# A change to a kernel

A Trainium2 kernel in raw Bass. Each change is traced through the code before it is run; then its result is given, and at the end why.

## The inputs

From the reference program:

~~~python
D_MODEL = 1024
BATCH = 1
SEQ = 1024
DEPTH = 1
DEC_BATCH = 8
DEC_SEQ = 8
PAST_LEN = 4096
PAGE_SIZE = 128
HEAD_DIM = 64
MIX_WIDTH = D_MODEL
RWKV_WIDTH = MIX_WIDTH // 2
ATTN_WIDTH = MIX_WIDTH - RWKV_WIDTH
RWKV_HEADS = RWKV_WIDTH // HEAD_DIM
ATTN_HEADS = ATTN_WIDTH // HEAD_DIM
DECAY_LORA = 32
AAA_LORA = 32
GATE_LORA = 96
RWKV_PROJ = 3 * RWKV_WIDTH + DECAY_LORA + AAA_LORA + GATE_LORA
IN_PROJ = RWKV_PROJ + 3 * ATTN_WIDTH
DILATED = ((128, 1), (512, 4), (2048, 16))
WIN_MAX = 2048
ROPE_THETA = 10000.0
N_GROUPS = 4
EXPERTS_PER_GROUP = 8
N_EXPERTS = N_GROUPS * EXPERTS_PER_GROUP
TOP_K_INNER = 2
EXPERT_FF = 256
PLE_DIM = 256
RMS_EPS = 1e-6
LNX_EPS = 1e-5 * HEAD_DIM
NEG_INF = -1e30
kernel_name = 'hymba_rwkv7_dilated_hmoe_step'
~~~

The reference program's inputs, by name, type and shape:

~~~text
x_prompt: float32 [1, 1024, 1024]
x_sample: float32 [8, 8, 1024]
cache_k_win: float32 [1, 8, 2048, 8, 64]
cache_v_win: float32 [1, 8, 2048, 8, 64]
state_wkv: float32 [1, 8, 8, 64, 64]
state_shift: float32 [1, 8, 1696]
p_prompt: float32 [1, 1, 1024, 256]
p_sample: float32 [1, 8, 8, 256]
norm_mix: float32 [1, 1024]
w_in: float32 [1, 1024, 3232]
mu_shift: float32 [1, 1696]
decay_w0: float32 [1, 512]
decay_w2: float32 [1, 32, 512]
iclr_a0: float32 [1, 512]
iclr_a2: float32 [1, 32, 512]
gate_g2: float32 [1, 96, 512]
k_k: float32 [1, 512]
k_a: float32 [1, 512]
r_k: float32 [1, 8, 64]
lnx_w: float32 [1, 512]
lnx_b: float32 [1, 512]
attn_out_norm: float32 [1, 512]
w_out: float32 [1, 1024, 1024]
norm_ffn: float32 [1, 1024]
router_group_w: float32 [1, 1024, 4]
router_group_b: float32 [1, 4]
router_expert_w: float32 [1, 1024, 32]
router_expert_b: float32 [1, 32]
expert_w_gate: float32 [1, 32, 1024, 256]
expert_w_up: float32 [1, 32, 1024, 256]
expert_w_down: float32 [1, 32, 256, 1024]
norm_ple: float32 [1, 1024]
ple_gate_w: float32 [1, 1024, 1024]
ple_proj: float32 [1, 256, 1024]
norm_final: float32 [1024]
~~~

## The kernel

This version passes the check below. Parts that the changes do not touch are left out, as marked.

~~~python
import numpy as np
import concourse.bass as bass
from concourse import mybir
from contextlib import ExitStack
D = 1024
KD = D // 128
S = 1024
NB, NT = 8, 8
TS = NB * NT
T = S + TS
CW = 64
NC = S // CW
NCH = NC + 1
# ... lines 14 to 19 left out
TT = 9
CHUNKS = [(0, 352), (352, 352), (704, 384)]
LOGC = float(np.exp(np.float64(-0.5)))
# ... lines 23 to 29 left out
PC = {}
# ... lines 31 to 36 left out
PCN = _at
def dyn(ap, i):
    return ap[:, bass.ds(i, 1)]
def shift_out(act, bank, n, raw, out, rest):
    a, w = CHUNKS[n]
    prompt = min(w, S - a)
    act.activation(out[:, a:a + w], bank[:, 0:w], ACT.Copy, scale=rest)
    return raw_out(act, bank, n, raw)
def shift_in(dve, raw, edge, ends, ends_ready, out, mu):
    rp, rs = raw[:, 0:S + 1], raw[:, S + 1:].rearrange("p (b t) -> p b t", b=NB)
    os_ = out[:, S:T].rearrange("p (b t) -> p b t", b=NB)
    dve.tensor_copy(rs[:, :, 0:1], edge.unsqueeze(2))
    dve.tensor_copy(ends.unsqueeze(2), rs[:, :, NT:NT + 1]).then_inc(ends_ready, 1)
    dve.scalar_tensor_tensor(out=out[:, 0:S], in0=rp[:, 0:S], scalar=mu, in1=out[:, 0:S], op0=ALU.mult, op1=ALU.add)
    dve.drain()
    return dve.scalar_tensor_tensor(out=os_, in0=rs[:, :, 0:NT], scalar=mu, in1=os_, op0=ALU.mult, op1=ALU.add)
def raw_out(act, bank, n, raw, rows=128):
# ... lines 54 to 60 left out
def inputs(nc, g):
    with ExitStack() as ctx:
        sb = lambda n, s: ctx.enter_context(nc.sbuf_tensor(n, s, f32))
        sem = g.sems["inputs"].__getitem__
        bank = g.bank
# ... lines 66 to 71 left out
        rows = (128, 32)
        x_in = [sem(f"x{i}") for i in range(6)]
        squared, summed, stripped, spread, meaned, rooted, normed, w_in, done, evac, tail, tail_evac, first, mixed, mixed_b, params = (
            sem(n) for n in NAMES["inputs"][6:])
        with nc.Block() as block:
# ... lines 77 to 118 left out
                def out(n):
                    act.wait_ge(done, n + 1)
                    raw_out(act, bank[3 + n], n, raw[0]).then_inc(evac, 1)
# ... lines 122 to 145 left out
            def _(pe):
# ... lines 147 to 159 left out
                def lora(n, ks):
                    a, w = CHUNKS[n]
                    for k in ks:
                        pe.wait_ge(normed, KD * n + k + 1)
                        mm = pe.matmul(bank[3 + n][:, 0:w], wl[:, k, 0:128], g.uT[:, k, a:a + w], start=(k == 0), stop=(k == KD - 1))
                        if k == KD - 1:
                            mm.then_inc(done, 1)
                def keys(n, ks):
                    a, w = CHUNKS[n]
                    for k in ks:
                        mm = pe.matmul(bank[n][:, 0:w], g.w3[:, 128 * (KD + k):128 * (KD + k) + 128], g.uT[:, k, a:a + w], start=(k == 0), stop=(k == KD - 1))
                        if k == KD - 1:
                            mm.then_inc(g.sems["early"]["k_mm"], 1)
# ... lines 173 to 243 left out
def rwkv(nc, g):
    with ExitStack() as ctx:
        sb = lambda n, s: ctx.enter_context(nc.sbuf_tensor(n, s, f32))
# ... lines 247 to 253 left out
        k, kk, v, tmp, lw, icl = (g.mixed[:, a:a + T] for a in range(3 * T, 9 * T, T))
        cum, cumb = sb("cum", [128, T]), sb("cumb", [128, T])
        bon = [sb(f"bon{i}", [128, T]) for i in range(2)]
        ar, bk = sb("ar", [128, NCH, 2, CW]), sb("bk", [128, NCH, 2, CW])
# ... lines 258 to 269 left out
        chunk_gain, seq_gain = sb("chunk_gain", [128, 2, NC]), sb("seq_gain", [128, 2, NB])
        bank = g.bank
        flat = lambda x: x.rearrange("p c t -> p (c t)")
        c3 = lambda x: x.rearrange("p (c t) -> p c t", c=NCH)
        gain, gain_before, gain_inv = cum, cumb, lw
# ... lines 275 to 280 left out
        key_rows, key_spread = flat(bv[:, :, :])[0:2 * TT, 0:128], tmp
        SPANS = ((0, 512), (512, 512), (1024, T - 1024))
        PARTS3 = ((0, 320), (320, 384), (704, 384))
# ... lines 284 to 304 left out
        at = {z: x for x, z in enumerate(SLOTS)}
# ... lines 306 to 310 left out
        CENTER, NORM_SPREAD, KEY_SPREAD = (7, 2, 3), (7, 2, 3), (2, 3, 7)
        center_bank = lambda j, n: bank[(7, 1, 0)[n] if j == J - 1 else CENTER[n]]
        param = lambda name, j: g.prm[:, PC[name] + j:PC[name] + j + 1]
        before = lambda j: j - 1 if j >= 1 else None
        after = lambda j: j + 1 if j + 1 < J else None
        def jobs(j):
            found = []
            if after(j) is not None:
                found += [(q, 0, j + 1) for q in "wa"]
                if j >= 0:
                    found += [("k", 0, j + 1)]
# ... lines 322 to 328 stand in the diff
                found += [("g", n, j - 1) for n in range(3)]
            if j == J - 1:
                found += [("q", 2, None)] + [("h", n, None) for n in range(3)]
# ... lines 332 to 338 stand in the diff
        def wait_made(engine, j, x):
            engine.wait_ge(s["b_slot"], NS * j + x + 1)
        def wait_read(engine, j, x):
            engine.wait_ge(free[x % 2], USES * j + x // 2 + 1)
        with nc.Block() as block:
            @block.sync
            def _(sp):
                def load_w3(q, j):
                    sp.dma_start(w3[:, KIND[q], :, :], g.d_wrkv[j, KIND[q]]).then_inc(s["w3_" + q], 16)
                def load_wwa(j):
                    sp.dma_start(wwa[j % 2][:, :], g.d_w2a2[:, 128 * j:128 * j + 128]).then_inc(wwa_in[j % 2], 16)
# ... lines 350 to 353 left out
                def spread_rows(rows, out, made, n, stored, landed):
                    sp.wait_ge(s[made], n)
                    sp.dma_start(g.rows[:, :, :].rearrange("h a t -> (h a) t"), rows).then_inc(s[stored], 16)
# ... lines 357 to 362 left out
                def next_w3(q, j):
                    if j + 1 < J:
                        sp.wait_ge(s[q + "_mm"], 3 * j + 3)
# ... lines 366 to 371 left out
                for j in range(-1, J + 1):
                    jn, jp = after(j), before(j)
                    if j == J:
                        sp.wait_ge(s["a_rkr"], J)
# ... lines 376 to 379 left out
                        sp.wait_ge(s["c_sev"], (NC + 1) * (J - 1) + NB + 4)
                    if jp is not None:
                        sp.wait_ge(s["c_sev"], (NC + 1) * (jp + 1))
                        sp.dma_start(g.o_pwkv[128 * jp:128 * jp + 128, :], st[:, NC % 2, :]).then_inc(g.c_outs, 16)
# ... lines 384 to 404 left out
                    if jn == J - 1:
                        for q in "rkv":
                            sp.wait_ge(s[q + "_mm"], 3 * J)
# ... lines 408 to 415 left out
            def _(pe):
                def head_sums(of, out):
                    for tt in range(TT):
                        n = rows_of(tt)
                        mm = pe.matmul(out[0:n, 2 * tt:2 * tt + 2], of[:, 128 * tt:128 * tt + n], g.headsel[:, :], start=True, stop=True)
                    return mm
                def sums_in_rows(of, out):
                    order = (0, TT - 1) + tuple(range(1, TT - 1))
                    for tt in order:
                        n = rows_of(tt)
                        mm = pe.matmul(out[0:2 * TT, 0:n], strip[:, TT - 1 - tt:3 * TT - 1 - tt], of[:, 128 * tt:128 * tt + n],
                                       start=(tt == order[0]), stop=(tt == order[-1]))
                    return mm
                def spread(of, out, part):
                    for tt in range(4 * part, min(4 * part + 4, TT)):
                        n = rows_of(tt)
                        for h in range(2):
                            mm = pe.matmul(out[E * h:E * h + E, 128 * (tt % 4):128 * (tt % 4) + n],
                                           of[0:n, 2 * tt + h:2 * tt + h + 1].broadcast_to([n, E]), g.ident[0:n, 0:n], start=True, stop=True)
                    return mm
                def project(q, n, p, out, rows):
                    a, w = CHUNKS[n]
                    for kd in rows:
                        mm = pe.matmul(out[:, 0:w], w3[:, KIND[q], kd, :], g.uT[:, kd, a:a + w], start=(kd == 0), stop=(kd == KD - 1))
                    if rows[-1] == KD - 1:
                        mm.then_inc(s[q + "_mm"], 1)
                def job(j, q, n, rows=range(KD)):
                    todo = jobs(j)
                    i = [z[:2] for z in todo].index((q, n))
                    p = todo[i][2]
                    a, w = CHUNKS[n]
                    out = bank[4 + i % 3]
                    if rows[0] == 0 and i >= 3:
                        qb, nb, pb = todo[i - 3]
                        if pb is None:
                            pe.wait_ge(s["t_ev"], nb + 1)
                        else:
                            pe.wait_ge(s[qb + "_ev"], 3 * pb + nb + 1)
                    elif rows[0] == 0 and j == J:
                        pe.wait_ge(s["t_ev"], 6)
                    if q in "wa":
                        at_ = slice(0, 32) if q == "w" else slice(32, 64)
                        pe.matmul(out[:, 0:w], wwa[p % 2][at_, :], g.tw[at_, a:a + w], start=True, stop=True).then_inc(s[q + "_mm"], 1)
                    elif q == "g":
                        if n == 0:
                            pe.wait_ge(wg_in[p % 2], 16 * (p // 2 + 1))
                        pe.matmul(out[:, 0:w], wg2[p % 2][:, :], g.sg[:, a:a + w], start=True, stop=True).then_inc(s["g_mm"], 1)
                    else:
                        if n == 0 and rows[0] == 0:
                            pe.wait_ge(s["w3_" + q], 16 * (p + 1))
                        project(q, n, p, out, rows)
# ... lines 467 to 485 left out
                def slot(j, x):
# ... lines 487 to 515 left out
                    elif z[0] == "start":
                        pe.wait_ge(s0_in[j % 2], 16 * (j // 2 + 1))
                        pe.wait_ge(s["a_ar1"], j + 1)
# ... lines 519 to 526 left out
                    elif z[0] == "bonus":
                        a, w = CHUNKS[z[1]]
                        pe.wait_ge(s["a_rkr"], j + 1)
                        mm = pe.matmul(out[:, 0:w], g.headones[:, :], tmp[:, a:a + w], start=True, stop=True)
                    elif z[0] == "gm":
                        pe.wait_ge(s["a_bk"], j + 1)
# ... lines 533 to 553 left out
                    else:
# ... lines 555 to 557 left out
                        for c in range(c0, c0 + m):
                            for hh in range(2):
                                o = (c - c0) * CW
                                if z[0] == "turned":
                                    mm = pe.matmul(out[hs(hh), o:o + CW], ar[hs(hh), c, 0, :], g.ident[hs(hh), hs(hh)], start=True, stop=True)
                                else:
                                    mm = pe.matmul(out[hs(hh), o:o + CW], wt[hs(hh), c, :], xa[j % 2][hs(hh), xs(hh, c), :], start=True, stop=True)
                    mm.then_inc(s["b_slot"], made)
                halves = (range(0, 4), range(4, 8))
                def first_jobs(j):
                    jn = after(j)
# ... lines 569 to 574 stand in the diff
                    def group(n):
                        if 0 <= j < J:
                            slot(j, 2 * n)
# ... lines 578 to 581 left out
                            attention_part(2 * KD + n - 10)
                    if 0 <= j < J:
# ... lines 584 to 593 stand in the diff
                            job(j, "a", n)
                        group(n)
# ... lines 596 to 602 stand in the diff
                            pe.wait_ge(s["d_sq"], 3 * jp + 3)
                            pe.wait_ge(s["d_in"], jp + 1)
                            (sums_in_rows if own and ahead else head_sums)(squares, bank[3]).then_inc(s["d_var"], 1)
                    if behind and not ahead:
                        pe.wait_ge(s["d_rec"], jp + 1)
                        for part in range(3):
                            spread(stat, bank[NORM_SPREAD[part]], part).then_inc(s["d_bc"], 1)
                    for n in range(6):
                        if ahead:
                            job(j, "r", n // 2, halves[n % 2])
                        if behind and n == 1:
                            for i in range(3):
                                job(j, "g", i)
# ... lines 616 to 626 stand in the diff
                        group(15 + n)
                    group(19)
                def products_am(j):
                    pe.wait_ge(s["a_k"], j + 1)
                    pe.wait_ge(s["r_ev"], 3 * j + 3)
# ... lines 632 to 667 left out
                def step_u(j, c):
# ... lines 669 to 671 left out
                    if c < NC:
                        pe.wait_ge(s["c_sev"], (NC + 1) * j + c + 1)
# ... lines 674 to 681 left out
                    if c == NC:
                        pe.wait_ge(s["c_sev"], (NC + 1) * (j + 1))
# ... lines 684 to 705 left out
                def inverse_and_steps(j):
# ... lines 707 to 722 left out
                    pe.wait_ge(s["a_query"], jp + 1)
# ... lines 724 to 753 left out
                    pe.wait_ge(s["c_um"], jp + 1)
                    pe.wait_ge(s["c_yev"], 2 * (jp + 1))
# ... lines 756 to 763 stand in the diff
            @block.scalar
            def _(act):
                def shift_out(j, q, n, b):
                    a, w = CHUNKS[n]
                    prompt = min(w, S - a)
                    col = J * KIND[q] + j
                    act.wait_ge(s[q + "_mm"], 3 * j + n + 1)
                    act.activation(OUT[q][:, a:a + w], b[:, 0:w], ACT.Copy, scale=rest[:, col:col + 1])
                    end = act.activation(RAW[q][:, 1 + a:1 + a + prompt], b[:, 0:prompt], ACT.Copy)
                    if prompt < w:
                        rs = RAW[q][:, S + 1:].rearrange("p (b t) -> p b t", b=NB)
                        end = act.activation(rs[:, :, 1:NT + 1], b[:, prompt:w].rearrange("p (b t) -> p b t", b=NB), ACT.Copy)
                    end.then_inc(s[q + "_ev"], 1)
                def attention_out(m):
                    i, n = m // 3, m % 3
# ... lines 779 to 793 stand in the diff
                        x = at[z]
                        b = bank[x % 2]
# ... lines 796 to 809 left out
                        else:
# ... lines 811 to 813 left out
                            end = act.activation((bv if z[0] == "bv" else wt)[:, c0:c0 + m, :], b[:, 0:m * CW].rearrange("p (c x) -> p c x", c=m), ACT.Copy)
                        end.then_inc(free[x % 2], 1)
                    def query_out():
                        act.wait_ge(s["a_ar1"], j + 1)
                        act.activation(query[:, :, :], ar[:, :, 1, :], ACT.Copy).then_inc(s["a_query"], 1)
# ... lines 819 to 825 stand in the diff
                        act.wait_ge(s["a_v"], jn)
# ... lines 827 to 834 stand in the diff
                        side(("turn",))
                    if j == J - 1:
                        act.wait_ge(s["a_rkr"], J)
                        attention_out(0)
                    if behind:
                        if jp:
                            act.wait_ge(g.rw_out, 16 * jp)
                        for n, (a, w) in enumerate(CHUNKS):
# ... lines 843 to 852 left out
                    if ahead:
                        act.wait_ge(s["a_cum"], jn + 1)
                        act.activation(gain_before[:, :], cumb[:, :], ACT.Exp, scale=-LOGC)
                        out("k", 1)
                    if behind:
                        act.wait_ge(s["d_eps"], jp + 1)
                        rows = norm_rows if ahead else stat[:, :]
                        act.activation(rows, rows, ACT.Sqrt).then_inc(s["d_root"], 1)
# ... lines 861 to 863 left out
                    if ahead:
# ... lines 865 to 867 left out
                        act.activation(gain[:, :], cum[:, :], ACT.Exp, scale=-LOGC).then_inc(s["a_exp"], 1)
                        act.wait_ge(s["a_kk"], jn + 1)
                        if behind:
                            act.wait_ge(s["n_stored"], 16 * (jp + 1))
                        act.activation(tmp[:, :], kk[:, :], ACT.Square).then_inc(s["a_sq"], 1)
# ... lines 873 to 876 left out
                    if own:
                        side(("bk", 2))
# ... lines 879 to 886 stand in the diff
                        out("r", 1)
                    if own:
                        side(("bk", 3))
# ... lines 890 to 892 left out
                    if own:
                        side(("turned", 2))
# ... lines 895 to 903 stand in the diff
                            act.wait_ge(s["d_bcx"], jp + 1)
                        if ahead:
# ... lines 906 to 927 left out
                def steps(j):
# ... lines 929 to 934 left out
                    for c in range(NCH):
                        act.wait_ge(s["c_u"], NCH * j + c + 1)
                        act.activation(uv[0:64, c, :, :], g.banks[0:64, 0:2, 0:E], ACT.Copy).then_inc(s["c_uev"], 1)
                        if c < NC:
                            act.activation(faded[:, :], st[:, c % 2, :], ACT.Copy, scale=chunk_gain[:, j % 2, c:c + 1]).then_inc(s["c_faded"], 1)
                        parts(1)
                        if c < NC and c % 8 == 7:
                            act.wait_ge(s["c_y"], NCH * j + c + 1)
                            act.activation(yT[:, (c - 7) * CW:(c + 1) * CW], bank[3][:, :], ACT.Copy).then_inc(s["c_yev"], 1)
                        if j == J - 1 and c in (4, 9):
                            attention_out(3 + c // 9)
                        parts(1)
                    act.wait_ge(s["c_y"], NCH * (j + 1))
# ... lines 948 to 955 stand in the diff
                    else:
                        for h in range(PARTS):
                            inverse_turned(0, h)
                    between(j)
            @block.vector
            def _(dve):
                def br(m, n):
                    return m.unsqueeze(1).broadcast_to([128, n, m.shape[-1]])
                def b3(b, m):
                    return b[:, 0:m * CW].rearrange("p (c t) -> p c t", c=m)
                def shift_in(j, q, part):
                    a, w = PARTS3[part]
                    w = min(w, S - a)
                    raw, out, mu = RAW[q], OUT[q], param(MU[q], j)
                    dve.wait_ge(s[q + "_ev"], 3 * j + part + 1)
                    if part == 2:
                        rs = raw[:, S + 1:].rearrange("p (b t) -> p b t", b=NB)
                        dve.tensor_copy(rs[:, :, 0:1], g.edges[:, J * KIND[q] + j, :].unsqueeze(2))
                        dve.tensor_copy(g.ends[:, J * KIND[q] + j, :], raw[:, S::NT + 1]).then_inc(s["ends"], 1)
                    end = dve.scalar_tensor_tensor(out=out[:, a:a + w], in0=raw[:, a:a + w], scalar=mu, in1=out[:, a:a + w], op0=ALU.mult, op1=ALU.add)
                    if part == 2:
                        dve.drain()
                        os_ = out[:, S:T].rearrange("p (b t) -> p b t", b=NB)
                        end = dve.scalar_tensor_tensor(out=os_, in0=rs[:, :, 0:NT], scalar=mu, in1=os_, op0=ALU.mult, op1=ALU.add)
                    return end
                def scan(j, n):
                    a, w = PARTS3[n]
                    dve.wait_ge(s["w_ev"], 3 * j + n + 1)
                    dve.tensor_tensor_scan(cum[:, a:a + w], g.keep[:, a:a + w], lw[:, a:a + w], 0.0, ALU.mult, ALU.add)
                def decay(j):
                    dve.drain()
# ... lines 987 to 993 stand in the diff
                    dve.drain()
# ... lines 995 to 1001 stand in the diff
                    def pairs(q):
                        x = at[("gm", q)]
                        c0, c1 = 4 * q, min(4 * q + 4, NCH)
                        wait_made(dve, j, x)
                        for hh in range(2):
                            dve.tensor_tensor(gm[:, c0:c1, hh, :], bank[hh][:, 0:128 * (c1 - c0)].rearrange("p (c x) -> p c x", c=c1 - c0),
                                              br(g.m_pair[:, 0 if c1 <= NC else 1, :], c1 - c0), ALU.mult).then_inc(free[hh], 1)
# ... lines 1009 to 1018 left out
                    if own:
# ... lines 1020 to 1028 left out
                        if ahead:
                            scan(jn, 0)
                        for n, (a, w) in enumerate(CHUNKS):
# ... lines 1032 to 1039 stand in the diff
                    if own:
                        pairs(0)
                    if ahead:
                        decay(jn)
                        keys(jn, 0)
                    if own:
# ... lines 1046 to 1056 left out
                    if behind:
                        dve.wait_ge(s["d_root"], jp + 1)
                        rows = norm_rows if ahead else stat[:, :]
                        dve.reciprocal(rows, rows).then_inc(s["d_rec"], 1)
# ... lines 1061 to 1076 left out
                    if behind:
                        dve.drain()
                        dve.scalar_tensor_tensor(out=cen, in0=cen, scalar=param("lnx_b", jp), in1=bon[jp % 2][:, :], op0=ALU.add, op1=ALU.add)
                    if behind:
                        dve.drain()
                        for n, (a, w) in enumerate(CHUNKS):
                            dve.wait_ge(s["g_mm"], 3 * jp + n + 1)
# ... lines 1084 to 1116 stand in the diff
                        shift_in(jn, "r", 2)
# ... lines 1118 to 1138 stand in the diff
                    for sub in range(2):
                        dve.wait_ge(s["b_am"], 2 * j + sub + 1)
# ... lines 1141 to 1159 left out
                def inverse_and_steps(j):
# ... lines 1161 to 1170 left out
                    if j < J:
                        first_parts(j)
                        shift_in(j, "v", 2).then_inc(s["a_v"], 1)
# ... lines 1174 to 1177 left out
                    for c in range(NCH):
                        parts(1)
                        if c < NC:
                            dve.wait_ge(s["c_s"], (NC + 1) * jp + c + 1)
                            dve.wait_ge(s["c_faded"], NC * jp + c + 1)
# ... lines 1183 to 1192 left out
                    dve.wait_ge(s["c_s"], (NC + 1) * (jp + 1))
                    dve.tensor_tensor(sn[:, :, :], bank[3][:, :].rearrange("p (b e) -> p b e", b=NB), s0[jp % 2][:, :, :], ALU.add)
                    dve.drain()
                    dve.tensor_tensor(sn[:, :, :], sn[:, :, :], seq_gain[:, jp % 2, :].unsqueeze(2).broadcast_to([128, NB, E]), ALU.mult).then_inc(s["d_in"], 1)
# ... lines 1197 to 1201 left out
                for h in range(2):
                    dve.memset(strip[hs(h), TT * (h + 1) - 1:TT * (h + 1)], 1.0)
# ... lines 1204 to 1210 stand in the diff
SCALE = E ** -0.5
NSEL = 1280
KB = NSEL // 128
def attention(nc, g):
    with ExitStack() as ctx:
        sb = lambda n, s: ctx.enter_context(nc.sbuf_tensor(n, s, f32))
        bank = g.bank
# ... lines 1218 to 1256 left out
        at = {}
# ... lines 1258 to 1265 left out
        with nc.Block() as block:
# ... lines 1267 to 1311 left out
            def _(pe):
                def project(j):
                    if j:
                        pe.wait_ge(s["q_w"], 16 * j)
                    else:
                        pe.wait_ge(g.qkv_in, 16)
                    for i in range(2 if j else 0):
                        for n, (a, w) in enumerate(CHUNKS):
                            if i and n:
                                pe.wait_ge(free[n - 1], uses(n - 1) * j)
                            for k in range(KD):
                                mm = pe.matmul(bank[QK[i][n]][:, 0:w], w3[:, k, i, :], g.uT[:, k, a:a + w], start=(k == 0), stop=(k == KD - 1))
                            mm.then_inc(s["q_mm"], 1)
                    if j:
                        pe.wait_ge(s["s_oev"], 2 * j)
                    value_tiles(j, 0, (0, 1, 2, 3))
                    if j == 0:
                        value_tiles(j, 2, (4, 5, 6))
                def value_tiles(j, p, tiles):
                    t0, m, b = VJ[p]
                    for t in tiles:
                        rows = min(128, T - 128 * t)
# ... lines 1334 to 1385 left out
                def spread(j, half):
                    x, = at["spread", half]
                    pe.wait_ge(s["s_rt"], 8 * j + 4 * half + 4)
                    wait_slot_free(pe, j, x)
                    for q in range(4):
                        for hh in range(2):
                            u = 8 * half + 2 * q + hh
                            mm = pe.matmul(bank[x % 2][hs(hh), 128 * q:128 * q + 128], rtotal[:, u:u + 1].broadcast_to([128, E]), g.ident[:, :],
                                           start=True, stop=True)
                    mm.then_inc(s["s_slot"], 1)
# ... lines 1396 to 1477 left out
            def _(act):
# ... lines 1479 to 1481 left out
                for j in range(J):
# ... lines 1483 to 1493 left out
                    def values_out(p):
                        t0, m, b = VJ[p]
                        act.wait_ge(s["v_mm"], v_count(j, p))
                        rows = min(128, T - 128 * t0)
# ... lines 1498 to 1540 left out
            def _(dve):
# ... lines 1542 to 1619 left out
                def normalise(j, half):
# ... lines 1621 to 1623 left out
                    cols = slice(512 * half, 512 * half + 512)
# ... lines 1625 to 1665 left out
G, EPG, NE, FF = 4, 8, 32, 256
# ... lines 1667 to 1685 left out
WSIZE = 2 * KD * FF + 2 * D
def rows_of(t):
    return min(128, T - 128 * t)
def split_weights(x):
    gate, up, down = x[:, 0:KD * FF], x[:, KD * FF:2 * KD * FF], x[:, 2 * KD * FF:WSIZE]
    cols = lambda v: v.rearrange("p (k f) -> p k f", k=KD)
# ... lines 1692 to 1699 left out
    at = bass.ds(e, 1)
# ... lines 1701 to 1704 left out
def feed_forward(nc, g):
    with ExitStack() as ctx:
        sb = lambda n, s, d=f32: ctx.enter_context(nc.sbuf_tensor(n, s, d))
        bank = g.bank
        wo = g.wo
        w0, w1, w3 = g.w01[:, 0:WSIZE], g.w01[:, WSIZE:2 * WSIZE], sb("we3", [128, WSIZE])
        weights = [split_weights(x) for x in (w0, w1, g.cache[:, 0:WSIZE], w3[:, :])]
        gain, junk = w1[:, 0:D], w1[:, D:2 * D]
# ... lines 1713 to 1716 left out
        at = 2 * D + 2 * T
# ... lines 1718 to 1754 left out
        with nc.Block() as block:
# ... lines 1756 to 1808 left out
            def _(pe):
                def project(t, parts=(0, 1)):
# ... lines 1811 to 2031 left out
            def _(dve):
# ... lines 2033 to 2041 left out
                def added(t):
                    r = rows_of(t)
                    part = lambda n, i: bank[2 * n + i][:, :] if t < TT - 1 else bank[2 * n][TS * i:TS * i + TS, :]
                    for i in range(2):
                        cols = slice(512 * i, 512 * i + 512)
# ... lines 2047 to 2049 left out
                    for i in range(2):
                        cols = slice(512 * i, 512 * i + 512)
# ... lines 2052 to 2235 left out
def later_passes(nc, g):
    with ExitStack() as ctx:
        sb = lambda n, s, d=f32: ctx.enter_context(nc.sbuf_tensor(n, s, d))
        bank = g.bank
# ... lines 2240 to 2343 left out
                    dve.tensor_copy(row[:, :, :], local[:, :, :]).then_inc(s["rows"], 1)
# ... lines 2345 to 2362 left out
def finish(nc, g):
    with ExitStack() as ctx:
        sb = lambda n, s: ctx.enter_context(nc.sbuf_tensor(n, s, f32))
        sem = g.sems["finish"].__getitem__
        bank = g.bank
# ... lines 2368 to 2377 left out
        with nc.Block() as block:
# ... lines 2379 to 2474 left out
            def _(act):
# ... lines 2476 to 2482 left out
                for t in range(TT):
# ... lines 2484 to 2489 left out
                    for i in range(2):
                        gate = bank[4 + 2 * (t % 2) + i][:, :] if t < TT - 1 else bank[4 + 2 * (t % 2)][TS * i:TS * i + TS, :]
# ... lines 2492 to 2498 left out
def masks():
# ... lines 2500 to 2522 left out
    own = np.arange(TS)[None, :]
# ... lines 2524 to 2535 left out
def lay_out(i):
    a = {k: np.asarray(v) for k, v in i.items()}
    x = np.concatenate([a["x_prompt"].reshape(S, D), a["x_sample"].reshape(TS, D)], 0)
    cols = np.zeros((128, PCN), np.float32)
    def put(name, v):
        k = -(-v.size // 128)
        for n in range(k):
            part = v[128 * n:128 * n + 128]
# ... lines 2544 to 2597 left out
def build(nc, g):
    with ExitStack() as ctx:
        sb = lambda n, s, d=f32: ctx.enter_context(nc.sbuf_tensor(n, s, d))
        g.banks = ctx.enter_context(nc.psum_tensor("banks", [128, 8, 512], f32))
        g.bank = [g.banks[:, i, :] for i in range(8)]
# ... lines 2603 to 2618 left out
        g.rows = nc.dram_tensor("head_rows", (2, TT, 128), f32, kind="Internal").ap()
# ... lines 2620 to 2688 left out
~~~

## The check

Each version is built for the chip and then run in the instruction-level simulator with its race detector on. The run must end, and the outputs must be finite and agree with the reference within bounds. A version can fail by a data race, a semaphore race, a deadlock, NaN or inf, wrong values, a read of memory that it has not written, or a refusal by the build. The simulator fills memory that was never written with NaN and refuses most reads of bytes that still belong to an earlier tile.

## Change 1, to the kernel above

~~~diff
--- before.py
+++ after.py
@@ -322,7 +322,7 @@
                 found += [(q, n, j + 1) for n in (1, 2) for q in "wa"]
                 if j >= 0:
                     found += [("k", n, j + 1) for n in (1, 2)]
-                found += [("r", 0, j + 1)]
+                found += [("r", 0, j + 1)] if j >= 0 else []
             if j == J - 1:
                 found += [("q", 0, None), ("q", 1, None)]
             if before(j) is not None:
@@ -332,7 +332,7 @@
             if after(j) is not None:
                 found += [("r", n, j + 1) for n in (1, 2)] + [("v", n, j + 1) for n in range(2)]
             return found
-        job_bank = lambda j, q, n: n if (j, q) == (-1, "k") else next(4 + i % 3 for i, z in enumerate(jobs(j)) if z[:2] == (q, n))
+        job_bank = lambda j, q, n: n if (j, q) == (-1, "k") else 3 if (j, q, n) == (-1, "r", 0) else next(4 + i % 3 for i, z in enumerate(jobs(j)) if z[:2] == (q, n))
         s = g.sems["rwkv"] | g.sems["early"]
         free = (s["b_free0"], s["b_free1"])
         wwa_in, wg_in, s0_in = (s["wwa_in0"], s["wwa_in1"]), (s["wg_in0"], s["wg_in1"]), (s["s0_in0"], s["s0_in1"])
@@ -569,6 +569,27 @@
                     pe.wait_ge(wwa_in[jn % 2], 16 * (jn // 2 + 1))
                     job(j, "w", 0)
                     job(j, "a", 0)
+                def opening():
+                    def first_r(rows):
+                        pe.wait_ge(s["w3_r"], 16)
+                        project("r", 0, 0, bank[job_bank(-1, "r", 0)], rows)
+                    pe.wait_ge(wwa_in[0], 16)
+                    for n, rows in enumerate((range(0, 3), range(3, 6), range(6, KD))):
+                        job(-1, "w", n)
+                        job(-1, "a", n)
+                        first_r(rows)
+                    job(-1, "r", 1)
+                    pe.wait_ge(s["a_sq"], 1)
+                    head_sums(tmp, bank[7]).then_inc(s["a_ss"], 1)
+                    job(-1, "r", 2, halves[0])
+                    pe.wait_ge(s["r_ev"], 1)
+                    pe.wait_ge(s["k_ev"], 3)
+                    pe.wait_ge(s["a_rec"], 1)
+                    for part in range(3):
+                        spread(kstat, bank[KEY_SPREAD[part]], part).then_inc(s["a_nb"], 1)
+                    job(-1, "r", 2, halves[1])
+                    job(-1, "v", 0)
+                    job(-1, "v", 1)
                 def between(j):
                     jn, jp = after(j), before(j)
                     ahead, behind, own = jn is not None, jp is not None, 0 <= j < J
@@ -584,10 +605,9 @@
                         pe.wait_ge(s["b_xev"], PER["x"] * (j + 1))
                         pe.wait_ge(s["b_tev"], PER["t"] * (j + 1))
                         pe.wait_ge(s["v_ev"], 3 * j + 3)
-                    if ahead and j <= 0:
+                    if j == 0:
                         first_jobs(j)
-                        if j == 0:
-                            job(j, "k", 0)
+                        job(j, "k", 0)
                     for n in range(3):
                         if ahead and n:
                             job(j, "w", n)
@@ -596,7 +616,7 @@
                     if behind and ahead or j == J - 1:
                         centers(jp)
                     for n in range(6):
-                        if ahead and j >= 0 and n >= 2:
+                        if ahead and n >= 2:
                             job(j, "k", n // 2, halves[n % 2])
                         group(3 + n)
                         if behind and n == 3:
@@ -616,11 +636,7 @@
                         group(9 + n)
                         if ahead and n == 1:
                             pe.wait_ge(s["a_sq"], jn + 1)
-                            (sums_in_rows if own and ahead else head_sums)(tmp, bank[7]).then_inc(s["a_ss"], 1)
-                        if ahead and not own and n == 3:
-                            pe.wait_ge(s["a_rec"], jn + 1)
-                            for part in range(3):
-                                spread(kstat, bank[KEY_SPREAD[part]], part).then_inc(s["a_nb"], 1)
+                            sums_in_rows(tmp, bank[7]).then_inc(s["a_ss"], 1)
                     for n in range(4):
                         if ahead:
                             job(j, "v", n // 2, halves[n % 2])
@@ -756,8 +772,7 @@
                     for hh in range(2):
                         mm = pe.matmul(bank[3][hs(hh), :], bkt[:, NC, hh, :], uvm[:, hh, :, :], start=True, stop=True)
                     mm.then_inc(s["c_s"], 1)
-                pe.wait_ge(s["ready"], 1)
-                between(-1)
+                opening()
                 for j in range(J + 1):
                     inverse_and_steps(j)
                     between(j)
@@ -779,15 +794,40 @@
                     a, w = CHUNKS[n]
                     act.wait_ge(s["t_mm"], m + 1)
                     act.activation((g.qr, g.kr)[i][:, a:a + w], bank[job_bank(J - 1, "qh"[i], n)][:, 0:w], ACT.Copy).then_inc(s["t_ev"], 1)
+                def lora(j, n):
+                    a, w = CHUNKS[n]
+                    for q in "wa":
+                        act.wait_ge(s[q + "_mm"], 3 * (j + 1) + n + 1)
+                        act.activation((lw if q == "w" else icl)[:, a:a + w], bank[job_bank(j, q, n)][:, 0:w], ACT.Sigmoid,
+                                       bias=param("w0" if q == "w" else "a0", j + 1)).then_inc(s[q + "_ev"], 1)
+                def opening():
+                    def out(q, n):
+                        shift_out(0, q, n, bank[job_bank(-1, q, n)])
+                    lora(-1, 0)
+                    act.wait_ge(s["ready"], 1)
+                    out("k", 0)
+                    lora(-1, 1)
+                    out("k", 1)
+                    lora(-1, 2)
+                    out("k", 2)
+                    out("r", 0)
+                    act.wait_ge(s["a_kk"], 1)
+                    act.activation(tmp[:, :], kk[:, :], ACT.Square).then_inc(s["a_sq"], 1)
+                    out("r", 1)
+                    act.wait_ge(s["a_max"], 1)
+                    act.activation(kstat[:, :], kstat[:, :], ACT.Sqrt).then_inc(s["a_root"], 1)
+                    act.wait_ge(s["a_cum"], 1)
+                    act.activation(gain_before[:, :], cumb[:, :], ACT.Exp, scale=-LOGC)
+                    act.activation(gain_inv[:, :], cum[:, :], ACT.Exp, scale=LOGC)
+                    act.drain()
+                    act.activation(gain[:, :], cum[:, :], ACT.Exp, scale=-LOGC).then_inc(s["a_exp"], 1)
+                    out("r", 2)
+                    out("v", 0)
+                    out("v", 1)
+                    shift_out(0, "v", 2, bank[0])
                 def between(j):
                     jn, jp = after(j), before(j)
                     ahead, behind, own = jn is not None, jp is not None, 0 <= j < J
-                    def lora(n):
-                        a, w = CHUNKS[n]
-                        for q in "wa":
-                            act.wait_ge(s[q + "_mm"], 3 * jn + n + 1)
-                            act.activation((lw if q == "w" else icl)[:, a:a + w], bank[job_bank(j, q, n)][:, 0:w], ACT.Sigmoid,
-                                           bias=param("w0" if q == "w" else "a0", jn)).then_inc(s[q + "_ev"], 1)
                     def out(q, n):
                         shift_out(jn, q, n, bank[job_bank(j, q, n)])
                     def side(z):
@@ -819,7 +859,7 @@
                     if own and not ahead:
                         query_out()
                     if ahead:
-                        lora(0)
+                        lora(j, 0)
                     if own:
                         side(("start",))
                     if ahead and jn:
@@ -827,8 +867,8 @@
                         act.wait_ge(s["a_rkr"], jn)
                         out("k", 0)
                     if ahead:
-                        lora(1)
-                        lora(2)
+                        lora(j, 1)
+                        lora(j, 2)
                     if own and ahead:
                         query_out()
                     if own:
@@ -879,8 +919,7 @@
                         side(("v", 2))
                     if ahead:
                         act.wait_ge(s["a_max"], jn + 1)
-                        rows = key_rows if own else kstat[:, :]
-                        act.activation(rows, rows, ACT.Sqrt).then_inc(s["a_root"], 1)
+                        act.activation(key_rows, key_rows, ACT.Sqrt).then_inc(s["a_root"], 1)
                     if own:
                         side(("turned", 1))
                     if ahead:
@@ -895,9 +934,8 @@
                         side(("bk", 4))
                         side(("v", 4))
                     if ahead:
-                        if own:
-                            wait_read(act, j, at[("bonus", 1)])
-                            wait_read(act, j, at[("bonus", 2)])
+                        wait_read(act, j, at[("bonus", 1)])
+                        wait_read(act, j, at[("bonus", 2)])
                         out("v", 0)
                     if own:
                         if behind and ahead:
@@ -948,8 +986,7 @@
                     act.activation(yT[:, S:T], bank[2][:, 0:CW], ACT.Copy).then_inc(s["c_last"], 1)
                     if j == J - 1:
                         attention_out(5)
-                act.wait_ge(s["ready"], 1)
-                between(-1)
+                opening()
                 for j in range(J + 1):
                     if j:
                         steps(j - 1)
@@ -987,7 +1024,7 @@
                     dve.tensor_tensor(cumb[:, :], cum[:, :], lw[:, :], ALU.subtract).then_inc(s["a_cum"], 1)
                     dve.wait_ge(s["a_ev"], 3 * j + 3)
                     dve.tensor_scalar(r[:, :], icl[:, :], -1.0, param("k_a", j), ALU.add, ALU.mult)
-                def keys(j, part):
+                def key_in(j, part):
                     a, w = PARTS3[part]
                     cols = slice(a, a + w)
                     shift_in(j, "k", part)
@@ -995,7 +1032,48 @@
                     end = dve.tensor_scalar(kk[:, cols], k[:, cols], param("k_k", j), None, ALU.mult)
                     if part == 2:
                         end.then_inc(s["a_kk"], 1)
+                def key_gated(part):
+                    a, w = PARTS3[part]
+                    cols = slice(a, a + w)
                     dve.scalar_tensor_tensor(out=k[:, cols], in0=r[:, cols], scalar=1.0, in1=k[:, cols], op0=ALU.add, op1=ALU.mult)
+                def keys(j, part):
+                    key_in(j, part)
+                    key_gated(part)
+                def factors(j):
+                    dve.drain()
+                    dve.wait_ge(s["a_exp"], j + 1)
+                    dve.scalar_tensor_tensor(out=ar[:, :, 0, :], in0=c3(kk[:, :]), scalar=-1.0, in1=c3(gain_before[:, :]), op0=ALU.mult, op1=ALU.mult)
+                    dve.tensor_tensor(bk[:, :, 0, :], c3(tmp[:, :]), c3(gain_inv[:, :]), ALU.mult).then_inc(s["a_k"], 1)
+                    dve.tensor_tensor(bk[:, :, 1, :], c3(k[:, :]), c3(gain_inv[:, :]), ALU.mult).then_inc(s["a_bk"], 1)
+                    dve.tensor_copy(chunk_gain[:, j % 2, :].unsqueeze(2), c3(gain[:, :])[:, 0:NC, CW - 1:CW])
+                    dve.tensor_copy(seq_gain[:, j % 2, :].unsqueeze(2), gain[:, S:T].rearrange("p (b t) -> p b t", b=NB)[:, :, NT - 1:NT])
+                    dve.drain()
+                    dve.tensor_tensor(ar[:, :, 1, :], c3(r[:, :]), c3(gain[:, :]), ALU.mult).then_inc(s["a_ar1"], 1)
+                    dve.scalar_tensor_tensor(out=tmp[:, :], in0=r[:, :], scalar=param("r_k", j), in1=k[:, :], op0=ALU.mult, op1=ALU.mult).then_inc(s["a_rkr"], 1)
+                    shift_in(j, "v", 0)
+                    shift_in(j, "v", 1)
+                def opening():
+                    for part in range(3):
+                        scan(0, part)
+                        key_in(0, part)
+                    decay(0)
+                    dve.drain()
+                    for part in range(3):
+                        key_gated(part)
+                    dve.wait_ge(s["a_ss"], 1)
+                    dve.tensor_scalar(kstat[:, 0:16], bank[7][:, 0:16], 1e-24, None, ALU.max)
+                    dve.tensor_scalar(kstat[0:64, 16:18], bank[7][0:64, 16:18], 1e-24, None, ALU.max).then_inc(s["a_max"], 1)
+                    dve.wait_ge(s["a_root"], 1)
+                    dve.reciprocal(kstat[:, :], kstat[:, :]).then_inc(s["a_rec"], 1)
+                    shift_in(0, "r", 0)
+                    shift_in(0, "r", 1)
+                    for n, (a, w) in enumerate(SPANS):
+                        dve.wait_ge(s["a_nb"], n + 1)
+                        dve.tensor_tensor(kk[:, a:a + w], kk[:, a:a + w], bank[KEY_SPREAD[n]][:, 0:w], ALU.mult)
+                    dve.drain()
+                    dve.tensor_tensor(tmp[:, :], kk[:, :], icl[:, :], ALU.mult)
+                    shift_in(0, "r", 2)
+                    factors(0)
                 def between(j):
                     jn, jp = after(j), before(j)
                     ahead, behind, own = jn is not None, jp is not None, 0 <= j < J
@@ -1032,8 +1110,6 @@
                             x = at[("bonus", n)]
                             wait_made(dve, j, x)
                             dve.tensor_tensor(bon[j % 2][:, a:a + w], bank[x % 2][:, 0:w], v[:, a:a + w], ALU.mult).then_inc(free[x % 2], 1)
-                    if ahead and not own:
-                        scan(jn, 0)
                     if ahead:
                         scan(jn, 1)
                         scan(jn, 2)
@@ -1084,33 +1160,21 @@
                             dve.tensor_tensor(cen[:, a:a + w], cen[:, a:a + w], bank[job_bank(j, "g", n)][:, 0:w], ALU.mult).then_inc(s["g_ev"], 1)
                     if ahead:
                         dve.wait_ge(s["a_ss"], jn + 1)
-                        if own:
-                            dve.tensor_scalar(key_rows, bank[7][0:2 * TT, 0:128], 1e-24, None, ALU.max).then_inc(s["a_max"], 1)
-                        else:
-                            dve.tensor_scalar(kstat[:, 0:16], bank[7][:, 0:16], 1e-24, None, ALU.max)
-                            dve.tensor_scalar(kstat[0:64, 16:18], bank[7][0:64, 16:18], 1e-24, None, ALU.max).then_inc(s["a_max"], 1)
+                        dve.tensor_scalar(key_rows, bank[7][0:2 * TT, 0:128], 1e-24, None, ALU.max).then_inc(s["a_max"], 1)
                         shift_in(jn, "r", 0)
                     if ahead:
                         dve.wait_ge(s["a_root"], jn + 1)
-                        rows = key_rows if own else kstat[:, :]
-                        dve.reciprocal(rows, rows).then_inc(s["a_rec"], 1)
+                        dve.reciprocal(key_rows, key_rows).then_inc(s["a_rec"], 1)
                     if own:
                         last_chunk("z16", 1)
                     if own:
                         pairs(3)
                     if ahead:
-                        if own:
-                            shift_in(jn, "r", 1)
-                            dve.wait_ge(s["k_landed"], 32 * jn)
-                            dve.tensor_tensor(kk[:, :], kk[:, :], key_spread, ALU.mult)
-                        else:
-                            for n, (a, w) in enumerate(SPANS):
-                                dve.wait_ge(s["a_nb"], n + 1)
-                                dve.tensor_tensor(kk[:, a:a + w], kk[:, a:a + w], bank[KEY_SPREAD[n]][:, 0:w], ALU.mult)
+                        shift_in(jn, "r", 1)
+                        dve.wait_ge(s["k_landed"], 32 * jn)
+                        dve.tensor_tensor(kk[:, :], kk[:, :], key_spread, ALU.mult)
                         dve.drain()
                         dve.tensor_tensor(tmp[:, :], kk[:, :], icl[:, :], ALU.mult)
-                        if not own:
-                            shift_in(jn, "r", 1)
                     if own:
                         last_chunk("x16", 1)
                     if ahead:
@@ -1118,21 +1182,9 @@
                     if own:
                         pairs(4)
                     if ahead:
-                        if own:
-                            wait_made(dve, j, at[("v", 4)])
-                            dve.wait_ge(s["a_query"], j + 1)
-                        dve.drain()
-                        dve.wait_ge(s["a_exp"], jn + 1)
-                        dve.scalar_tensor_tensor(out=ar[:, :, 0, :], in0=c3(kk[:, :]), scalar=-1.0, in1=c3(gain_before[:, :]), op0=ALU.mult, op1=ALU.mult)
-                        dve.tensor_tensor(bk[:, :, 0, :], c3(tmp[:, :]), c3(gain_inv[:, :]), ALU.mult).then_inc(s["a_k"], 1)
-                        dve.tensor_tensor(bk[:, :, 1, :], c3(k[:, :]), c3(gain_inv[:, :]), ALU.mult).then_inc(s["a_bk"], 1)
-                        dve.tensor_copy(chunk_gain[:, jn % 2, :].unsqueeze(2), c3(gain[:, :])[:, 0:NC, CW - 1:CW])
-                        dve.tensor_copy(seq_gain[:, jn % 2, :].unsqueeze(2), gain[:, S:T].rearrange("p (b t) -> p b t", b=NB)[:, :, NT - 1:NT])
-                        dve.drain()
-                        dve.tensor_tensor(ar[:, :, 1, :], c3(r[:, :]), c3(gain[:, :]), ALU.mult).then_inc(s["a_ar1"], 1)
-                        dve.scalar_tensor_tensor(out=tmp[:, :], in0=r[:, :], scalar=param("r_k", jn), in1=k[:, :], op0=ALU.mult, op1=ALU.mult).then_inc(s["a_rkr"], 1)
-                        shift_in(jn, "v", 0)
-                        shift_in(jn, "v", 1)
+                        wait_made(dve, j, at[("v", 4)])
+                        dve.wait_ge(s["a_query"], j + 1)
+                        factors(jn)
                 def first_parts(j):
                     cs = lambda sub: slice(8 * sub, 8 * sub + 8)
                     x = xa[j % 2]
@@ -1204,7 +1256,7 @@
                 dve.memset(raw_kv[:, 0:1], 0.0)
                 dve.memset(raw_r[:, 0:1], 0.0).then_inc(s["ready"], 1)
                 dve.drain()
-                between(-1)
+                opening()
                 for j in range(J + 1):
                     inverse_and_steps(j)
                     between(j)
~~~

### Trace

1. Hunks in order.
- `jobs(j)`: ("r",0) leaves the list for j = -1.
- `job_bank`: (-1,"r",0) becomes bank 3.
- PE: new `opening()` with lora jobs, r, head sums in bank 7, spreads into `KEY_SPREAD` banks 2, 3, 7, and v. `between` loses its j = -1 arms.
- PE: `pe.wait_ge(s["ready"], 1)` plus `between(-1)` becomes `opening()`.
- ACT: `lora(j, n)` is hoisted; `opening()` is new; the j = -1 arms go.
- ACT: `ready` is now waited after `lora(-1, 0)`.
- DVE: `keys` splits into `key_in` and `key_gated`; `factors` is factored out; `opening()` is new.

2. Job list for j = -1. Here after(-1) = 0 and before(-1) is None, assuming J > 1. The first lines give ("w",0), ("a",0), with k skipped. The next give w1, a1, w2, a2, then formerly r0. The g entries need `before`, so none. The end gives r1, r2, v0, v1. Any unseen condition on lines between is in the diff context: 322 to 328 and 332 to 338 are shown whole. New indices: w0 0, a0 1, w1 2, a1 3, w2 4, a2 5, r1 6, r2 7, v0 8, v1 9. Banks 4 + i%3: w0 4, a0 5, w1 6, a1 4, w2 5, a2 6, r1 4, r2 5, v0 6, v1 4. Order within `for n in (1, 2) for q in "wa"` is w1, a1, w2, a2, which matches the issue order in `opening`.

3. PE reuse waits in `job`, i >= 3 and rows[0] == 0. a1 waits w0's `w_ev` >= 1 (bank 4). w2 waits `a_ev` >= 1 (bank 5). a2 waits `w_ev` >= 2 (bank 6). r1 waits a1: `a_ev` >= 2 (bank 4). r2 waits w2: `w_ev` >= 3. v0 waits a2: `a_ev` >= 3. v1 waits r1: `r_ev` >= 2. Each reader is the previous occupant, so the bank chain is intact. The wait for r1 on `w3_r` is in `job` only for n == 0, but `first_r` waits 16 earlier. For v, `job(-1,"v",0)` waits `w3_v` >= 16. r and v are called without rows, giving rows = range(8), or halves; `project` indexes rows[-1] == 7 and increments once per n.

4. Bank 3 for r0. Who used bank 3 before? `inputs` has `lora(n)` writing `bank[3 + n]`, that is banks 3, 4, 5, evacuated by `raw_out(act, bank[3 + n], ...)` on ACT in its own Block. Keys go to banks 0, 1, 2 and increment `early`'s `k_mm`. Are the blocks joined by a barrier? Both are `with nc.Block()`; banks 4 and 5 were written by w0/a0 under the old code after only a `ready` wait that DVE sends, so the same lora banks rested on block end. What does the removed PE `ready` wait have done? `ready` is incremented by DVE after memsets on `strip`, `raw_kv[:, 0:1]` and `raw_r[:, 0:1]`. PE reads `strip` only in `sums_in_rows`, which opening does not use (`head_sums` uses `g.headsel`). Later uses of `strip`, from j = 0 on, follow `a_sq` or `d_sq` counts raised after DVE traffic: PE waited `a_ss`-chain `a_rec` in opening, and DVE's own increments come after the memset in queue order with a drain. DVE `a_rec` follows `ready` with `dve.drain()` between, so PE observes it. That is fine.

5. Does the removed wait order anything else for PE: for instance `g.tw`, made in `inputs` by ACT or DVE before rwkv's Block? Operands of lora are `wwa[0][at_]` (waited through `wwa_in[0]` >= 16) and `g.tw`. DVE's pre-`opening` lines 1197 to 1201 are left out, and could produce something PE reads; visible are `strip` memsets. In the old kernel ACT also waited `ready` first; now ACT's `lora(-1, 0)` precedes it. That reads bank 4/5 and `param("w0", 0)` from `g.prm`, writes `lw` and `icl` in `g.mixed`. `g.mixed` holds prior data from `inputs`? It is named mixed; `inputs` shift_in writes outputs there perhaps, but the left-out lines do not settle it. `raw[0]` of `inputs` has its own use, and the Block end separates it.
Is `ready` placed before ACT's writes to RAW? `out("k",0)` writes `RAW["k"][:, 1+a:...]`, columns from 1, and comes after `ready`. The memset is of column 0. Good.

6. ACT opening bank reads. k0, k1, k2 from `job_bank(-1,"k",n)` = n, banks 0, 1, 2. `shift_out` waits `k_mm` >= n+1. Lora n waits `w_mm` >= n+1. `out("r",0)` reads bank 3 after `r_mm` >= 1. `out("r",1)` bank 4, `out("r",2)` bank 5, v0 bank 6, v1 bank 4. `shift_out(0, "v", 2, bank[0])`: `v_mm` >= 3, which needs a third v projection into bank 0. It is not in `opening` of PE; who issues it? In the old code, for j = -1, the same v2 was presumably in left-out lines: `jobs` lists only `("v", n) for n in range(2)`, and DVE's `inverse_and_steps` has `shift_in(j, "v", 2).then_inc(s["a_v"], 1)` after `first_parts`, so v2 is projected in the PE's `inverse_and_steps(0)` or around it (lines 707 to 722, left out). In between, ACT's v2 out lies at the end (lines 906 to 927 left out). The PE wait "v_ev" >= 3*j+3 appears in between(j). So v2 in bank 0 belongs to a PE function not printed as changed.

7. Bank 0 before that v2. The k0 evacuation from bank 0 precedes PE's `pe.wait_ge(s["k_ev"], 3)` in opening, so PE may write bank 0 afterwards. That closes.

8. PE spread into banks 2, 3, 7. part 0 to bank 2: k2 read by ACT, `k_ev` >= 3. part 1 to bank 3: r0 read, `r_ev` >= 1. part 2 to bank 7: `head_sums` result in bank 7 read by DVE's two `tensor_scalar` before `a_max`, then ACT sqrt, then `a_rec`; PE waits `a_rec` >= 1. The wait closes it.
`head_sums(tmp, bank[7])`: `tmp` written by ACT's Square, `a_sq` waited. Nothing earlier in this Block writes bank 7.
The spread reads `kstat`: `of[0:n, 2*tt+h]`; written at 16 columns by 128 rows and rows 0:64 for columns 16:18. ACT's Sqrt and DVE's reciprocal cover `kstat[:, :]`, including rows 64:128 of columns 16:18. Is that initialised? The old code also read `kstat[:, :]` whole with the same two writes, so an initialisation lies in the left-out lines 1197 to 1201, or the tile is shaped to suit. No line changed there.

9. DVE opening order and ACT cross waits, hunting for a cycle. DVE: `scan(0,0)` waits `w_ev` >= 1; key_in(0) waits `k_ev` >= 1; scan 1 waits `w_ev` 2, key_in 1 `k_ev` 2; scan 2, key_in 2 likewise 3. ACT order: lora0, ready, k0, lora1, k1, lora2, k2, r0. No DVE dependency until `a_kk` (>= 1, raised by key_in part 2). PE at that time: lora jobs and first_r. ACT `out("r",0)` waits r_mm 1, raised by first_r(range(6, 8)); PE needs a2 wait `w_ev` >= 2 only. Fine.
Then ACT waits `a_kk`, squares, raises `a_sq`; `out("r",1)` waits r_mm 2: PE's r1 waits `a_ev` 2, done. PE then waits `a_sq`, head_sums, `a_ss`; r2 first half waits `w_ev` 3; then `r_ev` 1, `k_ev` 3, `a_rec`.
DVE: decay waits `a_ev` 3; raises `a_cum`; key_gated; waits `a_ss`; raises `a_max`; waits `a_root`. ACT after r1 waits `a_max`, raises `a_root`; waits `a_cum` (already), Exps, `a_exp`; `out("r",2)` waits r_mm 3. DVE: `a_rec`; shift_in r part 0 waits `r_ev` 1, part 1 `r_ev` 2; `a_nb`. PE after `a_rec` spreads, then r2 second half, r_mm 3. ACT proceeds, r_ev 3; DVE shift_in r2; factors waits `a_exp`. shift_in v0 waits v_ev 1. PE v1 waits `r_ev` 2. No cycle.

10. PARTS3 against CHUNKS: part 0 covers 0:320, part 1 320:704, chunks 0:352, 352:704, 704:1088. For `shift_in` part 1 reads columns 320 to 703 from raw, where raw column a maps to position a (shifted by one): raw[320..703], written by chunk 0 and 1 (raw 1..704). `wait r_ev >= 2` covers. `scan` part n waits `w_ev` n+1: lw 0:320 from chunk 0. Scan parts start with initial 0.0; at 320 and 704, multiples of 64, `g.keep` resets. Unchanged.

11. `key_in` body: `shift_in(j,"k",part)`, a left-out line (drain or similar), `kk = k*k_k`, `a_kk`. Previously `keys` gated `k` immediately using `r` = decay's last output. The gating is now after `decay(0)` and a `dve.drain()`. `shift_in` part 2 sample range: its `w = min(w, S-a)` prompt part 704:1024 and os_ 1024:1088 are written before kk over 704:1088; a drain context line 994 or 995 sits between (printed context ends at `dve.drain()` at hunk line 30, original 994: `shift_in(j, "k", part)` then unseen-free context `dve.drain()`). The hunk places `dve.drain()` between? The diff omits one line between, line 994 in the first listing, being `dve.drain()`? The first hunk shows `@@ -987,7 +1024,7` lines 987 to 993 and the listing prints line 994 `dve.drain()`. So yes.

12. `r` buffer conflict. decay writes `r[:, :]` = (icl-1)*k_a on DVE as scratch; ACT's `out("r",0)` writes `OUT["r"]` presumably the `r` region, `act.activation(OUT[q][:, a:a + w], ...)`. Is `OUT["r"]` the same as the scratch `r`? 
 The same name `r` is the receptance later: `factors` computes `ar[:, :, 1, :]` from `c3(r[:, :])`, and `param("r_k", j)` multiplies `r`. It does so right after `shift_in(0, "r", 2)`, whose destination is `OUT["r"]`. The dict's definition is left out, but these values can only reach `factors` if `OUT["r"]` is `r`, since no other printed line moves receptance into it. So decay borrows the receptance buffer as scratch for (icl-1)*k_a.

13. Order of the two writers in `opening`. ACT writes `r[:, 0:352]` in `out("r", 0)`, after `k2`, with only `r_mm` >= 1 waited. The one DVE-raised wait before it is `ready`, which precedes all DVE opening work. DVE writes `r[:, :]` in `decay(0)` after `w_ev` 3, `k_ev` 3 and `a_ev` 3, then reads it in `key_gated`. Those ACT increments all come before `out("r", 0)`, and none is `r_ev`. Nothing orders the two either way: DVE first waits `r_ev` in `shift_in(0, "r", 0)`, after gating.
`out("r", 1)` on 352:704 waits only `a_kk`, through the Square. In `opening`, `a_kk` is raised by `key_in(0, 2)`, before `decay(0)`, so it no longer implies that `r` was written or gated. In the old order decay came before `keys`, and `a_kk` followed decay's write of `r`. The split moved it ahead.
`out("r", 2)` follows `a_max`, which follows gating in DVE's queue, so it alone is ordered.

14. Remaining places. `tmp` Square by ACT and DVE's later `tmp` write are ordered by the `a_ss` chain. `lw`, as `gain_inv`, is overwritten by ACT after `a_cum`. `query` is untouched in opening. These hold.

15. Weighing. On every schedule ACT's r0 evacuation and DVE's scratch write and reads of `r` columns 0:352 lack an ordering edge, and so do r1's. Wrong values could follow (scratch over receptance, or receptance in the gate), but the race detector meets the unordered accesses first. No cycle was found. The forecast is a data race on `r` between ACT's `shift_out` and DVE's `decay` and `key_gated`.

Verdict before the run: it fails with a data race (chance of passing: 6 in 100).

### Result

The version failed with a data race.

~~~text
RaceCondition: Single-core race (core 0)
WRITE(mixed) without proper synchronization with prior op WRITE(mixed) which is Activation instruction #57, but this WRITE is only synchronized with Activation instructions through #56.
Prior Instruction I-5019 : ACT Activation wait:S[rwkv_r_mm]>=1 out=[dt.float32@mixed_set+1097:[[9792, 128], [1, 352]]] in=[dt.float32@banks_set+1536:[[4096, 128], [1, 352]], 0, dt.float32@rest_set:[[12, 128], [1, 1]], 0] func=ActivationFunctionType.Copy 
Current Instruction I-5816 : DVE TensorScalarPtr wait:S[rwkv_a_ev]>=3 out=[dt.float32@mixed_set+1097:[[9792, 128], [1, 1088]]] in=[dt.float32@mixed_set+8704:[[9792, 128], [1, 1088]], -1, dt.float32@prm_set+34:[[70, 128], [1, 1]]] op0=AluOpType.add reverse0=False op1=AluOpType.mult reverse1=False apply_transpose=False is_tensor_scalar_addr=False is_scalar_tensor_tensor=False is_tensor_tensor_scan=False negate_second_output=False 
~~~

## Trying a fix

Steps 12 and 13 found it. The prior write, ACT #57 at `mixed_set+1097`, is `out("r", 0)` behind `rwkv_r_mm`; the current one is `decay(0)` behind `rwkv_a_ev>=3`, synchronized through #56. Both r evacuations need an edge after all gating; `a_max` gives it.

~~~diff
--- before.py
+++ after.py
@@ -811,10 +811,10 @@
                     lora(-1, 2)
                     out("k", 2)
-                    out("r", 0)
                     act.wait_ge(s["a_kk"], 1)
                     act.activation(tmp[:, :], kk[:, :], ACT.Square).then_inc(s["a_sq"], 1)
-                    out("r", 1)
                     act.wait_ge(s["a_max"], 1)
                     act.activation(kstat[:, :], kstat[:, :], ACT.Sqrt).then_inc(s["a_root"], 1)
+                    out("r", 0)
+                    out("r", 1)
                     act.wait_ge(s["a_cum"], 1)
                     act.activation(gain_before[:, :], cumb[:, :], ACT.Exp, scale=-LOGC)
~~~

`a_max` is raised after `decay(0)` and all three `key_gated` calls in the DVE queue, so both writes of `r` now follow its use as scratch. No cycle appears: PE raises `a_ss` without `r_ev`, and its wait for `r_ev` comes before the spreads, after ACT can evacuate r0. Every count is unchanged. The remaining risk is a second fault behind the first, likely in left-out lines such as the setup before `ready`. Chance of passing: 86 in 100.

The patched version passed the check.

The pass confirms that `a_max`, raised after all gating, closes the race for `out("r", 0)` and `out("r", 1)` without a deadlock; the patched version was not run on a chip. It is a cure and keeps the early projection. The try asked for more than the race does: columns 0:704, which `out("r", 0)` and `out("r", 1)` write, are read by `key_gated(0)` and `key_gated(1)` alone, so the edge must follow `decay(0)` and those two calls, not all gating. It gives up the overlap of r0's and r1's evacuation with gating, and of r1's with `head_sums`. Not run: `decay(0)` and gating of parts 0 and 1 before `key_in(0, 2)`, with `out("r", 0)` behind `a_kk`.

## Why change 1 failed

The rule behind the message is that a second write to the same bytes by another engine needs a wait that covers the first. Before the change `decay(jn)` stood ahead of `keys`, so `a_kk` implied that the scratch had been written. In the old `between`, `out("r", 1)` is printed behind the waits for `a_kk` and `a_max`; that `out("r", 0)` also waited behind `a_kk` is likely, but its line is left out. On a chip the Trainium skill's architecture page calls unsynchronised access to the same memory a real hazard: gate values could replace receptance, or the reverse.

The trace in hindsight. The forecast was right; step 13 decided it, and the message confirms step 12's inference that `OUT["r"]` is `r`.

False steps:
- Step 4, "after only a `ready` wait": `first_jobs` also waited `wwa_in[jn % 2]`.
- Step 9, "No DVE dependency until `a_kk`": ACT waits `ready`, raised by DVE, after `lora(-1, 0)`.
- Step 9, "PE needs a2 wait `w_ev` >= 2 only": `first_r` also waits `w3_r` >= 16.
- Step 9, "waits `a_ev` 3; raises `a_cum`": `a_cum` is raised first.
- Step 11, "a left-out line (drain or similar)" and "printed context ends at `dve.drain()`": the hunk's context ends at `shift_in(j, "k", part)`, line 993, and line 994 is printed in the listing as `dve.drain()`. The step's conclusion holds.
- Step 13, "waits only `a_kk`, through the Square": `shift_out` also waits `r_mm` >= 2; `a_kk` is only the nearest wait that DVE raises.

Steps 5, 6 and 8 leaned on left-out lines (`g.mixed`, the third v projection, the `kstat` initialisation). The patched version's pass settles those for the simulator only. The message named only the r0 write; the patched version moves `out("r", 1)` behind `a_max` as well, so no run shows that second exposure by itself.

To carry over. When a prologue is reordered so that an engine evacuates a projection earlier, or so that another engine's use of the same buffer as scratch comes later, list every borrowed buffer, and check that some chain of waits orders the borrow's last access to the bytes before the evacuation writes them.
